# A change to a kernel

A Trainium2 kernel in raw Bass. Each change is traced through the code before it is run; then its result is given, and at the end why.

## The inputs

From the reference program:

~~~python
D_MODEL = 1024
BATCH = 1
SEQ = 512
DEPTH = 2
CTX_LEN = 256
GRID_W = 64
N_EVEN = (DEPTH + 1) // 2
N_ODD = DEPTH // 2
N_MOD = 9
D_FF = 2816
NORM_EPS = 1e-6
NEG_INF = -1e30
ROPE_BASE = 10000.0
NA_HEADS = 8
NA_HD = 64
NA_WIN_H = 8
NA_WIN_W = 16
NA_QB_W = 16
NA_KB_W = NA_QB_W + NA_WIN_W
NA_PROJ = 3 * NA_HEADS * NA_HD
DN_HEADS = 4
DN_DK = 128
DN_DV = 128
DN_CONV = 5
DN_CHUNK = 64
DN_QKV = DN_HEADS * (2 * DN_DK + DN_DV)
DN_PROJ = DN_QKV + DN_HEADS * DN_DV + 4 * DN_HEADS
EVEN_PROJ = NA_PROJ + DN_PROJ
EVEN_MIX_W = NA_HEADS * NA_HD + DN_HEADS * DN_DV
SWA_HEADS = 16
SWA_KV_HEADS = 4
SWA_HD = 64
SWA_WINDOW = 128
SWA_BLOCK = 128
ODD_PROJ = (SWA_HEADS + 2 * SWA_KV_HEADS) * SWA_HD
ODD_MIX_W = SWA_HEADS * SWA_HD
kernel_name = "hybrid_na_deltanet_swa_prefix_dit"
_drawn_inputs = setup_inputs
def setup_inputs(seed: int = 0) -> dict:
    key = jax.random.key(seed)
    ks = jax.random.split(key, 20)
    f32 = jnp.float32
    def nrm(k, shape, fan_in, gain=1.0):
        return jax.random.normal(k, shape, f32) * (gain * fan_in ** -0.5)
    dt = jnp.exp(jax.random.uniform(ks[14], (N_EVEN, 2, DN_HEADS), f32, math.log(1e-3), math.log(1e-1)))
    return {
        "x": jax.random.normal(ks[0], (BATCH, SEQ, D_MODEL), f32),
        "c": jax.random.normal(ks[1], (BATCH, D_MODEL), f32),
        "ctx": jax.random.normal(ks[2], (BATCH, CTX_LEN, D_MODEL), f32),
        "c_ctx": jax.random.normal(ks[3], (D_MODEL,), f32),
        "ada_w": nrm(ks[4], (DEPTH, D_MODEL, N_MOD * D_MODEL), D_MODEL, 0.5),
        "ada_b": 0.02 * jax.random.normal(ks[5], (DEPTH, N_MOD * D_MODEL), f32),
        "norm_g": 1.0 + 0.02 * jax.random.normal(ks[6], (DEPTH, 3, D_MODEL), f32),
        "ffn_w_up": nrm(ks[7], (DEPTH, 2, D_MODEL, 2 * D_FF), D_MODEL),
        "ffn_w_down": nrm(ks[8], (DEPTH, 2, D_FF, D_MODEL), D_FF),
        "even_w_in": nrm(ks[9], (N_EVEN, D_MODEL, EVEN_PROJ), D_MODEL),
        "even_w_out": nrm(ks[10], (N_EVEN, EVEN_MIX_W, D_MODEL), EVEN_MIX_W),
        "na_rpb": 0.1 * jax.random.normal(ks[11], (N_EVEN, NA_HEADS, 2 * NA_WIN_H - 1, 2 * NA_WIN_W - 1), f32),
        "dn_conv_w": nrm(ks[12], (N_EVEN, DN_CONV, DN_QKV), DN_CONV),
        "dn_a_log": jnp.log(jax.random.uniform(ks[13], (N_EVEN, 2, DN_HEADS), f32, 1.0, 16.0)),
        "dn_dt_bias": dt + jnp.log(-jnp.expm1(-dt)),
        "dn_norm_w": 1.0 + 0.02 * jax.random.normal(ks[15], (N_EVEN, DN_DV), f32),
        "odd_w_in": nrm(ks[16], (N_ODD, D_MODEL, ODD_PROJ), D_MODEL),
        "odd_w_out": nrm(ks[17], (N_ODD, ODD_MIX_W, D_MODEL), ODD_MIX_W),
        "swa_sink": jax.random.normal(ks[18], (N_ODD, SWA_HEADS), f32),
        "final_norm_g": 1.0 + 0.02 * jax.random.normal(ks[19], (D_MODEL,), f32),
    }
def setup_inputs(seed=0):
    import zlib
    import numpy as np
    out = dict(_drawn_inputs(seed))
    spreads = {}
    factors = {'norm_g': 7.243,
     'na_rpb': 23.609,
     'dn_norm_w': 8.0,
     'swa_sink': 8.0,
     'final_norm_g': 8.127}
    for name, (base, spread) in spreads.items():
        noise = np.random.default_rng([zlib.crc32(name.encode()), seed]).standard_normal(out[name].shape)
        drawn = base * np.exp(spread * noise) if base else spread * noise
        out[name] = __import__('jax').numpy.asarray(drawn.astype(out[name].dtype))
    for name, factor in factors.items():
        out[name] = (out[name] * factor).astype(out[name].dtype)
    return out
~~~

## The kernel

This version passes the check below. Parts that the changes do not touch are left out, as marked.

~~~python
import numpy as np
import concourse.bass as bass
from concourse import mybir
from contextlib import ExitStack
D = 1024
T_LAT, T_CTX = 512, 256
T = T_LAT + T_CTX
P = 128
KD = D // P
DEPTH = 2
N_MOD = 9
D_FF = 2816
# ... lines 13 to 16 left out
NA_HEADS, DN_HEADS, SWA_HEADS, SWA_KV = 8, 4, 16, 4
HD = 64
GRID_W, ROWS = 64, T_LAT // 64
NA_PROJ = 3 * NA_HEADS * HD
DN_QKV = DN_HEADS * 3 * P
CONV = 5
RAW_SLOTS, SPLIT_SLOTS = 4, 3
ADA_BUFS = 3
ADA_FIRST = KD
ADA_LAG = 4
RAW_LEAD = 2
FUSED = 3
# ... lines 29 to 35 stand in the diff
V_TILES = 9
LATE_NORMS = (0, 1, 2, 3, 4, 5)
TU = T + 2
AT = 512 - TU // 2 + 1
# ... lines 40 to 78 left out
SCAN = [[4, 5, 0, 1, 2, 3], [5, 4, 3, 2, 1, 0]]
# ... lines 80 to 152 left out
def build(nc, a, out, items):
    f32, f32r = mybir.dt.float32, mybir.dt.float32r
    ALU, ACT = mybir.AluOpType, mybir.ActivationFunctionType
    slots = weight_slots(items)
    slot_of = {x: n for n, (x, _, _) in enumerate(slots)}
    slot_at = np.concatenate([[0], np.cumsum([P * k * w for _, k, w in slots])]).tolist()
    number = {x: i for i, x in enumerate(items)}
# ... lines 160 to 185 left out
    late_items = [x for x in items if x[0] in ("gate", "up", "proj") and norm_of(x) in late_no]
# ... lines 187 to 190 left out
    fused, early = ahead[0], [x for x in late_items if norm_of(x) == 0][:EARLY]
    with ExitStack() as ctx:
        def sb(name, shape, dt=f32):
            return ctx.enter_context(nc.sbuf_tensor(name, shape, dt))
        def sem(name):
            return ctx.enter_context(nc.semaphore(name))
        h = sb("h", [P, KD, T])
        raw = [sb(f"raw{i}", [P, KD * P]) for i in range(RAW_SLOTS)]
        wh = [sb(f"wh{i}", [P, KD * P], f32r) for i in range(SPLIT_SLOTS)]
        wl = [sb(f"wl{i}", [P, KD * P], f32r) for i in range(SPLIT_SLOTS)]
        ada_w = [sb(f"ada_w{i}", [P, D]) for i in range(ADA_BUFS)]
        cb = sb("cb", [P, 2, D])
        ada_b = sb("ada_b", [P, DEPTH, N_MOD, KD])
        norm_g = sb("norm_g", [P, DEPTH * 3 + 1, KD])
        mod = sb("mod", [P, DEPTH, N_MOD, KD, 2])
        mean_w = sb("mean_w", [P, P])
        ones_w = sb("ones_w", [P, P])
        ident = sb("ident", [P, P])
        eps = sb("eps", [P, 1])
        rows = sb("rows", [P, 40])
        conv_w = sb("conv_w", [P, 12, CONV])
# ... lines 212 to 217 stand in the diff
        oss = sb("oss", [P, STEPS, 4])
        sink8 = sb("sink8", [P, 16])
        rpb_s = sb("rpb_s", [P, 63])
        smx, snb, sden, srec = (sb(n, [P, 56, 2]) for n in ("smx", "snb", "sden", "srec"))
        def region(name):
            guard = ExitStack()
            return guard, lambda n, shape, dt=f32: guard.enter_context(nc.sbuf_tensor(n, shape, dt))
        guard_u, ub = region("u")
# ... lines 226 to 234 stand in the diff
        al = fb("al", [P, KD, TU], f32r)
        sg = [fb(f"sg{i}", [P, TU]) for i in range(2)]
        af = [fb(f"af{i}", [P, TU]) for i in range(2)]
        ada_product = fb("ada_product", [P, D])
# ... lines 239 to 290 left out
        bias = [ada_w[i][:, :].rearrange("p (a k) -> p a k", a=2) for i in range(3)]
# ... lines 292 to 298 left out
        bias_final = nc.dram_tensor("bias_final", (3, 4, P, 4 * P), f32, kind="Internal").ap()
        bias_hbm = nc.dram_tensor("bias_hbm", (3, NA_HEADS, ROWS, 16, ROWS, 32), f32, kind="Internal").ap()
        psum = ctx.enter_context(nc.psum_tensor("psum", [P, 4096], f32))
# ... lines 302 to 308 stand in the diff
        start_product_done = sem("start_product_done")
        raw_loaded = [sem(f"raw_loaded{i}") for i in range(RAW_SLOTS)]
        start_loaded = [sem(f"start_loaded{i}") for i in range(ADA_FIRST)]
        ada_loaded = [sem(f"ada_loaded{i}") for i in range(ADA_BUFS)]
        ada_summed = sem("ada_summed")
        ada_biased = sem("ada_biased")
        hi_split, lo_split = sem("hi_split"), sem("lo_split")
        product_done = sem("product_done")
        eps_set = sem("eps_set")
        mod_ready = sem("mod_ready")
        squared, sq_summed, std_ready, rstd_ready = sem("squared"), sem("sq_summed"), sem("std_ready"), sem("rstd_ready")
        silu_done, glu_done, a_hi, a_lo = sem("silu_done"), sem("glu_done"), sem("a_hi"), sem("a_lo")
        h_updated = sem("h_updated")
        late_hi, late_lo, shift_hi, shift_lo = sem("late_hi"), sem("late_lo"), sem("shift_hi"), sem("shift_lo")
        ones_set, scaled, conv_biased, ab_biased = sem("ones_set"), sem("scaled"), sem("conv_biased"), sem("ab_biased")
        (conv_centre, conv_tap, convolved, staged, l2_squared, l2_std, l2_inv, l2_done, ab_read, gate_chain, gates_ready,
         cum_read, cum_scaled) = (sem(n) for n in
            "conv_centre conv_tap convolved staged l2_squared l2_std l2_inv l2_done ab_read gate_chain gates_ready cum_read cum_scaled".split())
        (dif_done, decay_ready, em_ready, eq_ready, lmat_done, a_ready, at_ready, qk_ready, x1_ready, y1_ready, n_ready, y_ready,
         x_ready, vb_ready, kd_ready, r_ready, qs_ready, vn_ready, s_ready, o_part, o_ready) = (sem("dn_" + n) for n in
            "dif_done decay_ready em_ready eq_ready lmat_done a_ready at_ready qk_ready x1_ready y1_ready n_ready y_ready x_ready vb_ready kd_ready r_ready qs_ready vn_ready s_ready o_part o_ready".split())
        (o_summed, o_std, o_inv, o_normed, dny_read, dny_hi, dny_lo) = (sem("dn_" + n) for n in
            "o_summed o_std o_inv o_normed y_read y_hi y_lo".split())
        z_loaded = [sem(f"z_loaded{j}") for j in range(len(zt))]
        rows_ready, rows_stored, rows_loaded = sem("rows_ready"), sem("rows_stored"), [sem(f"rows_loaded{d}") for d in range(2)]
        rotate_loaded = sem("rotate_loaded")
        masks_loaded, table_made, bias_made, nv_loaded, nqk_loaded, m8_loaded, rope_loaded = (sem(n) for n in
            "masks_loaded table_made bias_made nv_loaded nqk_loaded m8_loaded rope_loaded".split())
        bias_loaded = [sem(f"bias_loaded{i}") for i in range(3)]
        rpb_loaded, rpb_scaled, rpb_stored, bias_masked, bias_zeroed = (sem(n) for n in
            "rpb_loaded rpb_scaled rpb_stored bias_masked bias_zeroed".split())
        raw_bias_loaded = [sem(f"raw_bias_loaded{i}") for i in range(2)]
        bias_stored = [sem(f"bias_stored{i}") for i in range(2)]
        sink_scaled, sink_set, wmask_loaded = sem("sink_scaled"), sem("sink_set"), sem("wmask_loaded")
        (max_done, neg_max, exp_done, p0_normed, p1_normed, pt_act, pt_dve, inv_done, y_hi, y_lo, v_read, odd_read, rope_mul,
         rope_done) = (sem("at_" + n) for n in
            "max_done neg_max exp_done p0_normed p1_normed pt_act pt_dve inv_done y_hi y_lo v_read odd_read rope_mul rope_done".split())
        abs_done = sem("dn_abs_done")
        spilled_by = [sem(f"spilled_by{i}") for i in range(2)]
        out_ready, out_stored = sem("out_ready"), sem("out_stored")
# ... lines 349 to 358 left out
        def released(x):
            kind = x[0]
            n = no[kind][x] + 1
            if x in scaled_no:
                return [(scaled, scaled_no[x] + 1)]
# ... lines 364 to 370 stand in the diff
                return [(vb_ready, n)]
            if kind == "dnK":
# ... lines 373 to 418 left out
        tenants, before = {}, {}
        for x in items:
            banks = range(place[x][0], sum(place[x]))
            before[x] = list(dict.fromkeys(tenants[b] for b in banks if b in tenants))
            if x[0] == "O":
                mine = [y for y in before[x] if y[0] == "O" and (y[1] < 24) == (x[1] < 24)]
                if mine:
                    before[x] = [("O", 4 * group_of(x[1]) - 5)] if x[1] < 24 else [("O", 24 + 2 * (group_of(x[1]) - 6) - 3)]
                    before[x] = [y for y in before[x] if first_of_group(x[1]) and y in number and (y[1] < 24) == (x[1] < 24)]
                x = next(("O", u) for u in range(x[1], 56) if last_of_group(u))
            tenants.update({b: x for b in banks})
        def banks_of(x):
            return psum[:, 512 * place[x][0]:512 * sum(place[x])]
        def start_bank(k):
# ... lines 433 to 439 stand in the diff
            if x[0] == "norm":
                return [LAT] if x[1] >= 5 else [LAT, CTX]
            return [LAT] if x[:2] == ("out", 1) or x[:3] == ("proj", 1, "q") else [LAT, CTX]
        def x_before(*match):
            at = next(i for i, x in enumerate(items) if x[:len(match)] == match)
# ... lines 445 to 471 left out
        def out_tile(x):
            if x[0] == "gate":
                return sg[glu_no[x[1:]] % 2]
            if x[0] == "up":
                return af[glu_no[x[1:]] % 2]
            return sq[late_proj[x[1]].index(x) % 2]
# ... lines 478 to 508 left out
        def scores(x, a_):
            pair = banks_of(x)
# ... lines 511 to 585 left out
        def _(sp):
            weights_asked = [0]
            def load_raw(last):
                for n in range(weights_asked[0], min(last + 1, len(slots))):
                    _, k, w = slots[n]
                    if n >= RAW_SLOTS:
                        sp.wait_ge(lo_split, n - RAW_SLOTS + 1)
                    src = a["w"][slot_at[n]:slot_at[n + 1]].rearrange("(p c) -> p c", p=P)
                    sp.dma_start(raw[n % RAW_SLOTS][:, 0:k * w], src).then_inc(raw_loaded[n % RAW_SLOTS], 16)
                weights_asked[0] = max(weights_asked[0], last + 1)
            def load_start(k):
                src = a["scale_w"][PE_SCALES.index(k)] if k in PE_SCALES else a["ada_w"][0, 1, k]
                sp.dma_start(scale_w[k][:, :], src).then_inc(tile_loaded[k], 16)
                sp.dma_start(h[:, k, :], a["xT"][:, k, :]).then_inc(tile_loaded[k], 16)
            def load_ada_start(k):
                sp.dma_start(ada_start[k][:, :], a["ada_w"][ada_order[k]]).then_inc(start_loaded[k], 16)
# ... lines 602 to 606 left out
            sp.dma_start(cb[:, :, :].rearrange("p v d -> p (v d)"), a["c_rows"].to_broadcast([P, 2 * D])).then_inc(c_rows_loaded, 16)
# ... lines 608 to 610 left out
                load_ada_start(k)
            load_raw(FUSED)
            for dst, src in ((mean_w, "mean_w"), (ones_w, "ones_w"), (dn_w, "dn_w")):
# ... lines 614 to 627 stand in the diff
            def table(c):
                sp.dma_start(toeplitz[c], rpb8[:, :, 15 - c:63 - c]).then_inc(table_made, 16)
            def window(o, r, hd):
                sp.dma_start(bias_hbm[o, hd, r], toeplitz[:, hd, ROWS - 1 - r:2 * ROWS - 1 - r, 16 - 8 * o:48 - 8 * o]) \
                    .then_inc(bias_made, 16)
            def load_bias(u):
                jb, i = divmod(u, 4)
                sp.dma_start(bias[u % 3][:, :, 0:2 * P],
# ... lines 636 to 647 left out
            def load_rows(st, d):
                first = 8 * SCAN[d][st] + 4 * d
# ... lines 650 to 659 left out
            def load_ada(last):
                upto = ADA_FIRST + sum(len(plan[i]) for i in plan if i <= last)
                for n in range(asked[0], upto):
                    sp.wait_ge(ada_summed, on_dve(max(ADA_FIRST, n - ADA_BUFS + 1)))
                    sp.dma_start(ada_w[n % ADA_BUFS][:, :], a["ada_w"][ada_order[n]]).then_inc(ada_loaded[n % ADA_BUFS], 16)
                asked[0] = max(asked[0], upto)
            for x in items:
# ... lines 667 to 722 left out
                if x[0] == "proj" and x[1] == 0:
                    k = proj_order.index(x) - 12
                    if k == 0:
                        sp.wait_ge(bias_made, 16 * 3 * ROWS * NA_HEADS)
                        sp.wait_ge(ada_summed, on_dve(ADA_FIRST + sum(len(c) for i, c in plan.items() if i < number[x])))
                        sp.dma_start(ada_w[2][:, 0:6 * P], a["m8"]).then_inc(m8_loaded, 16)
# ... lines 729 to 741 left out
                if x == ("proj", 1, "k", 0):
                    sp.wait_ge(h_updated, res_no[x_before("proj", 1)] + 1)
                    for dst, src in ((rope_c, "rope_c"), (rope_s, "rope_s"), (rope_p, "rope_p")):
                        sp.dma_start(dst[:, :], a[src]).then_inc(rope_loaded, 16)
# ... lines 746 to 753 left out
        def _(pool):
            nc.gpsimd.memset(eps[:, :], EPS).then_inc(eps_set, 1)
            nc.gpsimd.memset(rstd[:, 0:1], 1.0).then_inc(ones_set, 1)
            nc.gpsimd.memset(rstd[:, TU - 1:TU], 1.0).then_inc(ones_set, 1)
            done = [FUSED]
            def split_up_to(n_slots):
                while done[0] < min(n_slots, len(slots)):
                    n = done[0]
# ... lines 762 to 769 stand in the diff
                nc.gpsimd.tensor_scalar(prob(u, 1), prob(u, 1), srec[:, u, 1:2], 1.0, ALU.mult, ALU.mult).then_inc(p1_normed, 1)
            for x in items:
                split_up_to(sum(number[y] <= number[x] + 2 for y, _, _ in slots))
# ... lines 773 to 792 left out
                elif x[0] == "proj" and x[1] == 0:
# ... lines 794 to 805 left out
                    if n == 13:
# ... lines 807 to 809 left out
                        for i in range(3):
                            nc.gpsimd.memset(bias[i][:, :, 2 * P:4 * P], 0.0).then_inc(bias_zeroed, 1)
# ... lines 812 to 827 left out
        def _(act):
            done = [0]
            def split_up_to(n_slots):
                while done[0] < min(n_slots, len(slots)):
# ... lines 832 to 840 stand in the diff
                k = KD * m + i
                if k >= 2:
                    act.wait_ge(sq_summed, k - 1)
                w = segs_of(norm_items[m])[-1][1]
                nc.scalar.activation(sq[i % 2][:, 0:w], h[:, i, 0:w], ACT.Square).then_inc(squared, 1)
            def norm_first(u):
                act.wait_ge(inv_done, u + 1)
                nc.scalar.activation(prob(u, 0), prob(u, 0), ACT.Copy, scale=srec[:, u, 0:1]).then_inc(p0_normed, 1)
# ... lines 849 to 856 left out
            def o_roots(first, last):
                act.wait_ge(o_summed, last)
# ... lines 859 to 866 left out
            def y_high(x):
                u = x[1]
                act.wait_ge(product_done, number[x] + 1)
                dst, src = y_target(uh if u < 24 else ah, u), y_source(group_bank(x), u)
# ... lines 871 to 877 left out
            def late_high(x, q):
                m, high = x[1], u_buffers(x[1])[0]
# ... lines 880 to 884 left out
                for v, (lo, hi) in enumerate((LAT, CTX)):
                    ins = nc.scalar.activation(high[:, q, u_cols(lo, hi)], h[:, q, lo:hi], ACT.Copy,
                                               scale=mod[:, m // 3, 3 * (m % 3) + 1, q, v:v + 1])
# ... lines 888 to 892 left out
            def finish_product(x):
                if x[0] == "proj" and x[1] == 0:
# ... lines 895 to 901 stand in the diff
                        ins = nc.scalar.activation(t, t, ACT.Silu, bias=b)
                    ins.then_inc(silu_done, 1)
                elif x[0] == "up":
                    g, c = glu_no[x[1:]], x[4]
                    act.wait_ge(glu_done, g + 1)
                    high = a_of(x)[0]
                    if lat_only(x):
                        ins = nc.scalar.activation(high[:, c, 0:T_LAT], parts[0][1], ACT.Copy)
# ... lines 910 to 956 left out
                else:
# ... lines 958 to 960 left out
                    if x[2] == "k":
                        _, t, b = parts[0]
                        nc.scalar.activation(sw_k[:, x[3], T_LAT:T], t, ACT.Identity, bias=b)
                    _, t, b = parts[-1]
                    to = rope_x[r % 2][:, :]
                    nc.scalar.activation(to, t, ACT.Identity, bias=b).then_inc(odd_read, 1)
            def gates():
# ... lines 968 to 973 left out
                nc.scalar.activation(sp_a[:, :, :], sp_e[:, :, :], ACT.Ln, bias=1.0).then_inc(gate_chain, 1)
                nc.scalar.activation(beta[:, :, :], ab[:, :, 8:16], ACT.Sigmoid).then_inc(gate_chain, 1)
            act.dma_start(c_cols[:, :, :], a["c_cols"]).then_inc(c_cols_loaded, 16)
            act.dma_start(ident[:, :], a["ident"]).then_inc(ident_loaded, 16)
# ... lines 978 to 981 left out
            for k in range(KD):
# ... lines 983 to 989 left out
                if k == 2:
                    act.wait_ge(c_rows_loaded, 16)
                    nc.scalar.activation(cb[:, :, :], cb[:, :, :], ACT.Silu).then_inc(c_rows_ready, 1)
            for x in items:
                i = number[x]
                split_up_to(sum(number[y] <= i + 2 for y, _, _ in slots))
                if x[0] == "norm":
                    m = norm_no[x]
                    last = segs_of(x)[-1][1]
                    act.wait_ge(product_done, i + 1)
                    if m:
                        act.wait_ge(rstd_ready, m)
                    if x == final:
                        nc.scalar.activation(std[:, 0:T_LAT // P], banks_of(x).rearrange("p (t c) -> p t c", c=512)[:, :, 0], ACT.Sqrt,
                                             bias=eps[:, :]).then_inc(std_ready, 1)
                        continue
                    nc.scalar.activation(std[:, 0:last], banks_of(x)[:, 0:last], ACT.Sqrt,
                                         bias=eps[:, :]).then_inc(std_ready, 1)
                    if x[1] in late_no and m:
# ... lines 1009 to 1017 stand in the diff
                    if x not in put_off and x not in early[:-1]:
                        finish_product(x)
                    if x == ("proj", 0, "nv", 0):
                        split_up_to(slot_of["proj", 0, "nv", 3] + 1)
                        gates()
                elif x[0] == "l2":
# ... lines 1024 to 1027 left out
                    nc.scalar.activation(l2_root, banks_of(x)[:, 0:T], ACT.Sqrt, bias=eps[:, :]).then_inc(l2_std, 1)
# ... lines 1029 to 1037 left out
                elif x[0] == "dnT":
                    act.wait_ge(product_done, i + 1)
                    nc.scalar.activation(dAT[work(x)][:, :, :], pair4(banks_of(x), 0), ACT.Copy).then_inc(at_ready, 1)
# ... lines 1041 to 1044 left out
                elif x[0] == "dnY":
                    d, k, b = x[2], x[3], work(x)
                    act.wait_ge(product_done, i + 1)
                    if k < LEVELS - 1:
                        nc.scalar.activation(dY[b][:, :, :], pair4(banks_of(x), 0), ACT.Copy).then_inc(y_ready, 1)
                    else:
                        nc.scalar.activation(dY[b][even_part[d], :, odd_part[d]], quarter(x)[even_part[d]], ACT.Copy).then_inc(y_ready, 1)
# ... lines 1052 to 1058 left out
                elif x[0] == "dnU":
                    act.wait_ge(product_done, i + 1)
                    nc.scalar.activation(dVn[work(x)][:, :, :], pair4(banks_of(x), 0), ACT.Copy).then_inc(vn_ready, 1)
# ... lines 1062 to 1085 left out
                elif x[0] == "PT":
                    u = x[1]
                    if x in pt_act_no:
# ... lines 1089 to 1091 left out
                        lo, hi = dve_tiles(u), 2 * width(u) // P
# ... lines 1093 to 1098 left out
                if x[0] in ("proj", "l2") and l2_after(x) is not None:
                    j = l2_after(x)
                    act.wait_ge(convolved, 12)
                    if j >= 2:
                        act.wait_ge(product_done, number[l2_items[j - 2]] + 1)
# ... lines 1104 to 1118 left out
                if x in dny_split_at:
                    j = dny_split_at[x]
                    act.wait_ge(product_done, number[("dnO", LAST, 1)] + 1)
                    act.wait_ge(dny_read, j + 1)
                    nc.scalar.activation(uh[:, 4:8, u_tile(DNY[j])], y_tile(DNY[j]), ACT.Copy).then_inc(dny_hi, 1)
# ... lines 1124 to 1132 left out
        def _(dve):
            def add_square(m, i):
# ... lines 1135 to 1139 left out
                else:
                    dve.wait_ge(sq_summed, k)
                    w = segs_of(norm_items[m])[-1][1]
                    nc.vector.tensor_tensor(sumsq[:, 0:w], sumsq[:, 0:w], sq[i % 2][:, 0:w], ALU.add).then_inc(sq_summed, 1)
            def shift_low(m):
                high, low = u_buffers(m)
                dve.wait_ge(shift_hi, late_no[m] + 1)
# ... lines 1147 to 1152 stand in the diff
                if m and q == 0:
                    shift_low(m)
                dve.wait_ge(late_hi, KD * late_no[m] + q + 1)
                for v, (lo, hi) in enumerate((LAT, CTX)):
                    cols = u_cols(lo, hi)
                    ins = nc.vector.scalar_tensor_tensor(out=low[:, q, cols], in0=h[:, q, lo:hi],
                                                         scalar=mod[:, m // 3, 3 * (m % 3) + 1, q, v:v + 1],
                                                         in1=high[:, q, cols].bitcast(f32), op0=ALU.mult, op1=ALU.subtract)
                ins.then_inc(late_lo, 1)
            def scale_product(x):
                dve.wait_ge(product_done, number[x] + 1)
                if x[0] == "up" and glu_no[x[1:]] >= 2:
                    dve.wait_ge(a_lo, glu_no[x[1:]] - 1)
                if x[0] == "proj" and late_proj[x[1]].index(x) >= 2:
# ... lines 1167 to 1169 left out
                    elif y[2] == "ab":
                        dve.wait_ge(product_done, number[("abt",)] + 1)
# ... lines 1172 to 1176 left out
                t, bank = out_tile(x)[rows_], banks_of(x)[rows_]
                if x in early:
                    nc.vector.tensor_tensor(t[:, 1:1 + T], bank[:, AT:AT + T], rstd[:, 1:1 + T], ALU.mult).then_inc(scaled, 1)
                elif lat_only(x):
                    nc.vector.tensor_tensor(t[:, 0:T_LAT + 2], bank[:, U_LAT - 1:TU], rstd[rows_, U_LAT - 1:TU], ALU.mult).then_inc(scaled, 1)
                else:
                    nc.vector.tensor_tensor(t[:, :], bank[:, AT:AT + TU], rstd[rows_, :], ALU.mult).then_inc(scaled, 1)
# ... lines 1184 to 1192 stand in the diff
                    if x in early:
                        copy_bias(x)
                parts = pieces(x)
                if x[0] == "up":
                    g, c = glu_no[x[1:]], x[4]
# ... lines 1198 to 1204 stand in the diff
                    ins.then_inc(glu_done, 1)
                    dve.wait_ge(a_hi, g + 1)
                    high, low = a_of(x)
                    if lat_only(x):
                        ins = nc.vector.tensor_tensor(low[:, c, 0:T_LAT], parts[0][1], high[:, c, 0:T_LAT].bitcast(f32),
                                                      ALU.subtract)
# ... lines 1211 to 1215 left out
            def conv_taps(c):
# ... lines 1217 to 1219 left out
                for n, j in enumerate((0, 1, 3, 4)):
# ... lines 1221 to 1223 left out
                    for (lo, hi), t, _ in pieces(proj_order[c]):
                        first, last = lo - min(sh, 0), hi - max(sh, 0)
# ... lines 1226 to 1229 left out
            def gates():
                dve.wait_ge(gate_chain, 5)
                nc.vector.scalar_tensor_tensor(out=decay[:, :, :], in0=ab[:, :, 0:8], scalar=0.0, in1=sp_a[:, :, :],
                                               op0=ALU.max, op1=ALU.add).then_inc(gate_chain, 1)
# ... lines 1234 to 1237 left out
            def start_gains(k):
                term = mod[:, 0, 1, k, :]
                if k in PE_SCALES:
                    dve.wait_ge(start_product_done, PE_SCALES.index(k) + 1)
                    term = start_bank(k)
                else:
                    dve.wait_ge(gain_summed, 2 * (k - sum(q < k for q in PE_SCALES)) + 2)
                nc.vector.tensor_scalar(mod[:, 0, 1, k, :], term, scale_one[:, k:k + 1], norm_g[:, 0, k:k + 1],
                                        ALU.add, ALU.mult).then_inc(start_gain, 1)
            def start_scale(k):
# ... lines 1248 to 1250 left out
                for v in range(2):
                    if n + v:
                        dve.wait_ge(gain_summed, n + v)
                    nc.vector.scalar_tensor_tensor(out=start_product[:, :], in0=scale_w[k][:, :], scalar=1.0, in1=cb[:, v, :],
                                                   op0=ALU.mult, op1=ALU.mult,
                                                   accum_out=mod[:, 0, 1, k, v:v + 1]).then_inc(gain_summed, 1)
            def low_split(n):
# ... lines 1258 to 1264 stand in the diff
                                        ALU.add).then_inc(start_shift, 1)
            def o_inverses(group, first, last):
                dve.wait_ge(o_std, group + 1)
                nc.vector.reciprocal(oss[:, first:last, :], oss[:, first:last, :]).then_inc(o_inv, 1)
                dve.wait_ge(o_inv, group + 1)
            def o_norms(first, last):
                for j in range(first, last):
                    oa = o_acc[:, DNY[j], :].rearrange("p (h e) -> p h e", e=P)
                    nc.vector.tensor_tensor(oa, oa, oss[:, j, :].unsqueeze(2).to_broadcast([P, 4, P]), ALU.mult).then_inc(o_normed, 1)
            def y_low(j):
                dve.wait_ge(dny_hi, j + 1)
                nc.vector.tensor_tensor(ul[:, 4:8, u_tile(DNY[j])], y_tile(DNY[j]), uh[:, 4:8, u_tile(DNY[j])].bitcast(f32),
                                        ALU.subtract).then_inc(dny_lo, 1)
            def a_matrix(x):
                d, n, tile, b = x[2], group(x), SCAN[x[2]][x[1]], work(x)
                dve.wait_ge(product_done, number[x] + 1)
# ... lines 1281 to 1287 left out
                nc.vector.tensor_tensor(dA[b][:, :, :], dA[b][:, :, :], ident[:, :].unsqueeze(1).to_broadcast([P, 4, P]),
                                        ALU.add).then_inc(a_ready, 1)
            def state_update(x):
                d, tile, n = x[2], SCAN[x[2]][x[1]], group(x)
                dve.wait_ge(product_done, number[x] + 1)
# ... lines 1293 to 1302 left out
            def output_add(x):
                d, st, tile, n, b = x[2], x[1], SCAN[x[2]][x[1]], group(x), work(x)
                oa = o_acc[:, tile, :].rearrange("p (h e) -> p h e", e=P)
                first = SCAN[1 - d].index(tile) > st or (SCAN[1 - d].index(tile) == st and d == 0)
                dve.wait_ge(product_done, number[x] + 1)
# ... lines 1308 to 1384 left out
            for x in items:
# ... lines 1386 to 1558 left out
                elif x[0] == "O" and last_of_group(x[1]):
                    u = x[1]
                    dve.wait_ge(y_hi, group_of(u) + 1)
                    high, low = (uh, ul) if u < 24 else (ah, al)
                    dst, src, hi = y_target(low, u), y_source(group_bank(x), u), y_target(high, u)
# ... lines 1564 to 1600 left out
                        ada_term(*c[:2])
        @block.tensor
        def _(pe):
# ... lines 1604 to 1612 stand in the diff
                n = slot_of[x]
                pe.wait_ge(lo_split, n + 1)
                for k in range(slots[n][1]):
                    if ready:
                        ready(k)
                    ins = dense_step(x, k, xh, xl)
                return ins
            def start_scale(k):
# ... lines 1621 to 1626 left out
                for q in range(KD):
                    ins = nc.tensor.matmul(start_bank(k), scale_w[k][:, P * q:P * q + P], c_cols[:, q, :],
                                           start=q == 0, stop=q == KD - 1)
                    if n == len(PE_SCALES) - 1 and q == 0:
                        ins.then_inc(product_done, 1)
# ... lines 1632 to 1643 stand in the diff
                i = number[x]
                pair = banks_of(x)
                for y in before[x]:
                    for signal in released(y):
                        pe.wait_ge(*signal)
                if x == ("start",):
                    start_scale(0)
                    start_scale(1)
                    for k in range(KD):
                        pe.wait_ge(late_lo, k + 1)
                        for y in fused:
                            if k == 0:
                                pe.wait_ge(lo_split, slot_of[y] + 1)
# ... lines 1657 to 1663 left out
                elif x[0] == "bias":
                    pass
                elif x in fused:
                    pass
# ... lines 1668 to 1673 stand in the diff
                        for t in range(T_LAT // P):
                            nc.tensor.matmul(pair[:, 512 * t:512 * t + 1], sumsq[:, P * t:P * t + P], mean_w[:, 0:1], start=True, stop=False)
                        pe.wait_ge(squared, KD * (norm_no[x] + 1))
                        for t in range(T_LAT // P):
                            ins = nc.tensor.matmul(pair[:, 512 * t:512 * t + 1], sq[(KD - 1) % 2][:, P * t:P * t + P], mean_w[:, 0:1],
# ... lines 1679 to 1691 left out
                elif x[0] == "abt":
                    pe.wait_ge(ab_biased, 1)
                    t_ab = out_tile(("proj", 0, "ab", 0))
                    for t in range(STEPS):
                        ins = nc.tensor.transpose(pair[:, 16 * t:16 * t + 16], t_ab[0:16, u_cols(P * t, P * t + P)], ident[0:16, 0:16])
                    ins.then_inc(product_done, 1)
                elif x in slot_of:
                    m = u_source(x)
# ... lines 1700 to 1707 stand in the diff
                        ready = lambda k: pe.wait_ge(late_lo, KD * late_no[m] + k + 1)
                    if x[0] == "down" and x[4] == 0:
                        first = glu_no[next(y for y in items if y[0] == "up" and y[1:4] == x[1:4])[1:]]
                        ready = lambda k: pe.wait_ge(a_lo, first + k + 1)
# ... lines 1712 to 1714 left out
                    src = a_of(x) if x[0] == "down" else u_of(x)
                    dense(x, *src, ready=ready).then_inc(product_done, 1)
# ... lines 1717 to 1833 left out
                elif x[0] == "vt":
                    if x[1] == 0:
                        pe.wait_ge(nv_loaded, 16 * 4)
                        for m in range(2 * x[2], min(2 * x[2] + 2, V_TILES)):
                            first = 64 * m if m < 7 else T_LAT + P * (m - 7)
# ... lines 1839 to 1901 left out
def mixer_weight(x, inputs):
    if x[0] == "proj" and x[1] == 0:
        w, i = inputs["even_w_in"][0], x[3]
        first = {"nq": 0, "nk": 512, "nv": 1024, "dq": NA_PROJ, "dk": NA_PROJ + 512, "dv": NA_PROJ + 1024,
                 "z": NA_PROJ + DN_QKV, "ab": NA_PROJ + DN_QKV + DN_HEADS * P}[x[2]]
        return w[:, first + P * i:first + (16 if x[2] == "ab" else P * i + P)]
    if x[0] == "proj":
# ... lines 1909 to 1911 left out
        first = SWA_HEADS * HD + (0 if x[2] == "k" else SWA_KV * HD)
# ... lines 1913 to 1983 left out
~~~

## The check

Each version is built for the chip and then run in the instruction-level simulator with its race detector on. The run must end, and the outputs must be finite and agree with the reference within bounds. A version can fail by a data race, a semaphore race, a deadlock, NaN or inf, wrong values, a read of memory that it has not written, or a refusal by the build. The simulator fills memory that was never written with NaN and refuses most reads of bytes that still belong to an earlier tile.

## Change 1, to the kernel above

~~~diff
--- before.py
+++ after.py
@@ -29,7 +29,7 @@
 EARLY = 6
 PE_SCALES = (0, 1, 2, 4, 6)
 CHUNKS_BEFORE_NORM, CHUNKS_BEFORE_FOURTH = 2, 5
-BIAS_AT = 6
+BIAS_AT = 4
 NEG = -1e30
 PT_LAG = 2
 PROBS = PT_LAG + 1
@@ -212,6 +212,7 @@
         dn_w = sb("dn_w", [P, 1])
         sq = [sb(f"sq{i}", [P, TU]) for i in range(2)]
         c_cols, scale_one = sb("c_cols", [P, KD, 2]), sb("scale_one", [P, KD])
+        shift_x = sb("shift_x", [P, KD, 4], f32r)
         sumsq = sb("sumsq", [P, T])
         std = sb("std", [P, T])
         rstd = sb("rstd", [P, TU])
@@ -226,9 +227,10 @@
         uh = ub("uh", [P, KD, TU], f32r)
         ul = ub("ul", [P, KD, TU], f32r)
         guard, tb = region("start")
+        start_wh = [tb(f"start_wh{i}", [P, KD * P], f32r) for i in range(FUSED)]
+        start_wl = [tb(f"start_wl{i}", [P, KD * P], f32r) for i in range(FUSED)]
         scale_w = [tb(f"scale_w{i}", [P, D]) for i in range(KD)]
-        ada_start = [tb(f"ada_start{i}", [P, D]) for i in range(4)] + ada_w[0:2] + scale_w[EARLY:]
-        early_w = scale_w[0:EARLY]
+        ada_start = [tb(f"ada_start{i}", [P, D]) for i in range(2)] + ada_w[0:2] + scale_w[0:4]
         guard.close()
         guard, fb = region("ffn")
         ah = fb("ah", [P, KD, TU], f32r)
@@ -302,7 +304,7 @@
         ident_loaded, const_loaded = sem("ident_loaded"), sem("const_loaded")
         c_cols_loaded, c_rows_loaded, c_rows_ready, terms_loaded = (sem(n) for n in
             "c_cols_loaded c_rows_loaded c_rows_ready terms_loaded".split())
-        early_loaded, bias_copied, gain_summed = sem("early_loaded"), sem("bias_copied"), sem("gain_summed")
+        bias_copied, gain_summed = sem("bias_copied"), sem("gain_summed")
         tile_loaded = [sem(f"tile_loaded{i}") for i in range(KD)]
         c_cols_ready, scale_one_set, start_gain, start_shift = (sem(n) for n in
             "c_cols_ready scale_one_set start_gain start_shift".split())
@@ -364,7 +366,7 @@
             if kind == "start":
                 return [(start_gain, KD)]
             if kind == "bias":
-                return [(bias_copied, EARLY)]
+                return [(bias_copied, 2 * EARLY)]
             if kind in RESIDUAL:
                 return [(h_updated, res_no[x] + 1)]
             if kind == "dnV" and x[1] == LAST:
@@ -433,7 +435,11 @@
             b = PE_SCALES.index(k) % 2
             return banks_of(("start",))[:, 512 * b:512 * b + 2]
         def bias_columns(x):
-            return banks_of(("bias",))[:, 2 * early.index(x):2 * early.index(x) + 2]
+            return banks_of(("bias",))[:, 4 * early.index(x):4 * early.index(x) + 4]
+        def high_weight(n):
+            return start_wh[n] if n < FUSED else wh[n % SPLIT_SLOTS]
+        def low_weight(n):
+            return start_wl[n] if n < FUSED else wl[n % SPLIT_SLOTS]
         def segs_of(x):
             if x[0] in ("gate", "up", "down"):
                 return segments(x[1], x[2])
@@ -614,14 +620,10 @@
                 sp.dma_start(dst[:, :], a[src]).then_inc(const_loaded, 16)
             sp.dma_start(rows[:, :], a["rows"].to_broadcast([P, 40])).then_inc(const_loaded, 16)
             sp.dma_start(conv_w[:, :, :], a["conv_w"]).then_inc(const_loaded, 16)
-            for k in range(2, EARLY):
+            for k in range(2, 4):
                 load_ada_start(k)
-            sp.wait_ge(start_gain, EARLY)
-            for n, x in enumerate(early):
-                src = a["w"][slot_at[slot_of[x]]:slot_at[slot_of[x] + 1]].rearrange("(p c) -> p c", p=P)
-                sp.dma_start(early_w[n][:, :], src).then_inc(early_loaded, 16)
-            sp.wait_ge(start_gain, KD)
-            for k in range(EARLY, KD):
+            sp.wait_ge(start_gain, 4)
+            for k in range(4, KD):
                 load_ada_start(k)
             sp.dma_start(rpb_s[0:120, :], a["rpb"]).then_inc(rpb_loaded, 16)
             windows = [(o, r, hd) for o in range(3) for r in range(ROWS) for hd in range(NA_HEADS)]
@@ -762,8 +764,8 @@
                     _, k, w = slots[n]
                     pool.wait_ge(lo_split, n)
                     pool.wait_ge(hi_split, n + 1)
-                    nc.gpsimd.tensor_tensor(wl[n % SPLIT_SLOTS][:, 0:k * w], raw[n % RAW_SLOTS][:, 0:k * w],
-                                            wh[n % SPLIT_SLOTS][:, 0:k * w].bitcast(f32), ALU.subtract).then_inc(lo_split, 1)
+                    nc.gpsimd.tensor_tensor(low_weight(n)[:, 0:k * w], raw[n % RAW_SLOTS][:, 0:k * w],
+                                            high_weight(n)[:, 0:k * w].bitcast(f32), ALU.subtract).then_inc(lo_split, 1)
                     done[0] += 1
             def norm_second(u):
                 pool.wait_ge(inv_done, u + 1)
@@ -832,9 +834,10 @@
                     n = done[0]
                     _, k, w = slots[n]
                     act.wait_ge(raw_loaded[n % RAW_SLOTS], 16 * (n // RAW_SLOTS + 1))
-                    if n >= SPLIT_SLOTS:
-                        act.wait_ge(product_done, number[slots[n - SPLIT_SLOTS][0]] + 1)
-                    nc.scalar.activation(wh[n % SPLIT_SLOTS][:, 0:k * w], raw[n % RAW_SLOTS][:, 0:k * w],
+                    if n >= FUSED + SPLIT_SLOTS:
+                        y = slots[n - SPLIT_SLOTS][0]
+                        act.wait_ge(product_done, number[("bias",) if y in early[FUSED:-1] else y] + 1)
+                    nc.scalar.activation(high_weight(n)[:, 0:k * w], raw[n % RAW_SLOTS][:, 0:k * w],
                                          ACT.Copy).then_inc(hi_split, 1)
                     done[0] += 1
             def square(m, i):
@@ -895,7 +898,7 @@
                     conv_silu(proj_order.index(x) - 2)
                 act.wait_ge(scaled, scaled_no[x] + 1)
                 if x in early:
-                    act.wait_ge(bias_copied, early.index(x) + 1)
+                    act.wait_ge(bias_copied, 2 * early.index(x) + 2)
                 parts = pieces(x)
                 if x[0] == "gate":
                     for seg, t, b in parts:
@@ -1009,9 +1012,11 @@
                         for y in ahead[x[1]]:
                             finish_product(y)
                 elif x[0] == "bias":
-                    split_up_to(EARLY + 2)
                     act.wait_ge(start_shift, 1)
+                    for v in range(2):
+                        nc.scalar.activation(shift_x[:, :, 1 - v], mod[:, 0, 0, :, v], ACT.Copy)
                     shift_high(0, uh)
+                    split_up_to(EARLY + 1)
                     for y in early[:-1]:
                         finish_product(y)
                 elif x in scaled_no:
@@ -1147,6 +1152,9 @@
                 for v, col in ((0, TU - 1), (1, 0)):
                     ins = nc.vector.tensor_tensor(low[:, :, col], mod[:, m // 3, 3 * (m % 3), :, v],
                                                   high[:, :, col].bitcast(f32), ALU.subtract)
+                if m == 0:
+                    for v in range(2):
+                        ins = nc.vector.tensor_tensor(shift_x[:, :, 3 - v], mod[:, 0, 0, :, v], shift_x[:, :, 1 - v].bitcast(f32), ALU.subtract)
                 ins.then_inc(shift_lo, 1)
             def late_low(x, q):
                 m, (high, low) = x[1], u_buffers(x[1])
@@ -1184,9 +1192,10 @@
             def copy_bias(x):
                 dve.wait_ge(product_done, number[("bias",)] + 1)
                 dve.wait_ge(scaled, scaled_no[x] + 1)
-                t, columns = out_tile(x), bias_columns(x)
-                nc.vector.tensor_copy(t[:, 0:1], columns[:, 1:2])
-                nc.vector.tensor_copy(t[:, TU - 1:TU], columns[:, 0:1]).then_inc(bias_copied, 1)
+                ends, columns, n = out_tile(x)[:, 0:TU:TU - 1], bias_columns(x), 2 * early.index(x)
+                nc.vector.tensor_copy(ends, columns[:, 0:2]).then_inc(bias_copied, 1)
+                dve.wait_ge(bias_copied, n + 1)
+                nc.vector.tensor_tensor(ends, columns[:, 2:4], ends, ALU.add).then_inc(bias_copied, 1)
             def finish_product(x):
                 if x not in early[:FUSED + 1]:
                     scale_product(x)
@@ -1198,7 +1207,7 @@
                     dve.wait_ge(scaled, scaled_no[x] + 1)
                     dve.wait_ge(silu_done, g + 1)
                     if x in early:
-                        dve.wait_ge(bias_copied, early.index(x) + 1)
+                        dve.wait_ge(bias_copied, 2 * early.index(x) + 2)
                     gate = [t for _, t, _ in pieces(("gate",) + x[1:])]
                     for (_, t, b), sg_part in zip(parts, gate):
                         ins = nc.vector.scalar_tensor_tensor(out=t, in0=t, scalar=b, in1=sg_part, op0=ALU.add, op1=ALU.mult)
@@ -1258,7 +1267,7 @@
                 dve.wait_ge(hi_split, n + 1)
                 if n:
                     dve.wait_ge(lo_split, n)
-                nc.vector.tensor_tensor(wl[n][:, :], raw[n][:, :], wh[n][:, :].bitcast(f32), ALU.subtract).then_inc(lo_split, 1)
+                nc.vector.tensor_tensor(low_weight(n)[:, :], raw[n][:, :], high_weight(n)[:, :].bitcast(f32), ALU.subtract).then_inc(lo_split, 1)
             def start_shifts():
                 dve.wait_ge(ada_summed, on_dve(ADA_FIRST))
                 nc.vector.tensor_tensor(mod[:, 0, 0, :, :], mod[:, 0, 0, :, :], ada_b[:, 0, 0, :].unsqueeze(2).to_broadcast([P, KD, 2]),
@@ -1604,9 +1613,10 @@
             def dense_step(x, k, xh, xl):
                 n, pair = slot_of[x], banks_of(x)
                 K, w = slots[n][1:]
-                for wt, xt, first, last in ((wh, xh, k == 0, False), (wh, xl, False, False), (wl, xh, False, k == K - 1)):
+                high, low = high_weight(n), low_weight(n)
+                for wt, xt, first, last in ((high, xh, k == 0, False), (high, xl, False, False), (low, xh, False, k == K - 1)):
                     for lo, hi, cols in moving(x):
-                        ins = nc.tensor.matmul(pair[0:w, lo:hi], wt[n % SPLIT_SLOTS][:, k * w:(k + 1) * w],
+                        ins = nc.tensor.matmul(pair[0:w, lo:hi], wt[:, k * w:(k + 1) * w],
                                                xt[:, k, cols], start=first, stop=last)
                 return ins
             def dense(x, xh, xl, ready=None):
@@ -1632,12 +1642,13 @@
                 ins.then_inc(start_product_done, 1)
             def early_biases():
                 pe.wait_ge(scaled, scaled_no[early[FUSED]] + 1)
-                pe.wait_ge(early_loaded, 16 * EARLY)
-                pe.wait_ge(start_shift, 1)
-                for n, y in enumerate(early):
+                pe.wait_ge(shift_lo, 1)
+                for y in early:
+                    n, bank = slot_of[y], bias_columns(y)
                     for k in range(KD):
-                        ins = nc.tensor.matmul(bias_columns(y), early_w[n][:, P * k:P * k + P], mod[:, 0, 0, k, :],
-                                               start=k == 0, stop=k == KD - 1)
+                        nc.tensor.matmul(bank, high_weight(n)[:, P * k:P * k + P], shift_x[:, k, :], start=k == 0, stop=False)
+                        ins = nc.tensor.matmul(bank[:, 0:2], low_weight(n)[:, P * k:P * k + P], shift_x[:, k, 0:2],
+                                               start=False, stop=k == KD - 1)
                 ins.then_inc(product_done, 1)
             fresh_norm = [-1]
             for x in items:
@@ -1668,6 +1679,7 @@
                 elif x[0] == "norm":
                     if x[1] == 0:
                         pe.wait_ge(const_loaded, CONSTS)
+                        pe.wait_ge(ident_loaded, 16)
                         pe.wait_ge(ident_loaded, 16)
                     if x == final:
                         pe.wait_ge(sq_summed, KD * (norm_no[x] + 1) - 1)
@@ -1700,8 +1712,6 @@
                     ready = None
                     if x == early[-1]:
                         ready = lambda k: early_biases() if k == BIAS_AT else None
-                    if x == late_items[EARLY]:
-                        pe.wait_ge(shift_lo, 1)
                     if x[0] in ("gate", "up", "proj") and fresh_norm[0] != m:
                         fresh_norm[0] = m
                         pe.wait_ge(shift_lo, late_no[m] + 1)
~~~

### Trace

1. Hunks in order:
- `BIAS_AT` goes from 6 to 4.
- `shift_x` [P, 8, 4] f32r is added.
- The start region gains `start_wh`/`start_wl`; `ada_start` becomes two own tiles, `ada_w[0:2]` and `scale_w[0:4]`; `early_w` goes.
- `early_loaded` goes.
- The release of "bias" becomes `2 * EARLY`.
- `bias_columns` becomes 4 wide; `high_weight`/`low_weight` are added.
- SP drops the `early_w` loads and waits `start_gain` 4.
- Pool's low split and ACT's high split go through the helpers; ACT's slot wait changes.
- The `bias_copied` waits become `2 * index + 2`.
- ACT's bias item fills `shift_x` and moves `split_up_to` behind `shift_high(0, uh)`.
- DVE's `shift_low` fills `shift_x` columns 2 and 3.
- `copy_bias` becomes a copy and an add.
- `low_split` and `dense_step` use the helpers.
- `early_biases` waits `shift_lo` and uses split weights.
- A second `ident_loaded` wait appears in norm 0.
- The `shift_lo` wait at `late_items[EARLY]` goes.

2. Space and overlay. The start region is 6 × 4096 + 8 × 4096 + 2 × 4096 = 65536 bytes. The ffn region is at least 24640 × 2 + 4 × 3080 + 4096 = 65696 bytes. The region's peak does not rise; `shift_x` adds 128 bytes outside it.
The overlay does change: by these offsets `sg0` at 49280 lies on `scale_w[6]`, and `ada_product`, at about 61600, lies on `ada_start[1]` (61440 to 65536). `sg0` is written after norm 0, and the fused products read gains from all eight scale tiles before that. Whether a start term writes `ada_product` while `ada_start[1]` is still due depends on left-out lines; this stays open.

3. SP reloads. `sp.wait_ge(start_gain, 4)` precedes loads of `ada_start[4..7]`, that is `scale_w[0..3]`. `start_gains(k)` waits `start_product_done` for k = 0, 1, 2, and `gain_summed` 2 × (3 − 3) + 2 = 2 for k = 3. With gains in rising k, four gains mean that the four tiles have been read. Loads 2 and 3 go into `ada_w[0:2]`, as before.

4. Columns and arithmetic. ACT puts v = 0 in column 1 and v = 1 in column 0; DVE puts the low parts in 3 and 2. The removed copy put v = 1 at column 0 of the tile and v = 0 at TU − 1. `0:TU:TU - 1` names columns 0 and 769, so the order agrees. High weight times four columns, plus low weight times two, then columns 0:2 plus 2:4, gives the three-term product. Only one add input is in PSUM, as the Trainium skill's PSUM page requires of VectorE.

5. Accumulation bits. For each y, `start=k == 0` writes all four columns, later matmuls have start=False, and a group ends before the next opens. A later start clears bits, not data, so finished columns survive. The bank holds 24 columns. This closes.

6. `bias_copied` counts. For index 0 the copy brings 1, the add waits 1 and brings 2; for index 5 the last add brings 12. The consumers wait 2 to 12, and the release wants 12. The add's own read of `ends` is ordered by the wait of n + 1.

7. `shift_x` visibility. ACT issues two copies and then `shift_high`, whose increment DVE awaits through `shift_hi`. The Trainium skill gives ScalarE a strict FIFO queue, so the two copies precede. PE reads `shift_x` after `shift_lo` 1, carried by DVE's last write.

8. Weight slots. Slots 0 to 2 live in `start_wh`, and slots 3, 4, 5 in `wh[0]`, `wh[1]`, `wh[2]`. Slot 6 reuses `wh[0]`. The condition `n >= FUSED + SPLIT_SLOTS` holds at 6, and `slots[3]` is `early[3]`, a member of `early[FUSED:-1]`, so ACT waits `product_done >= number[("bias",)] + 1`. That protects `early[3]`'s weight until the bias matmuls have read it. Slot 7 has the same wait through `early[4]`; slot 8 waits on `early[5]`.

9. Question: does ACT meet slot 6's wait before it has issued what the bias matmuls need? They need `pe.wait_ge(shift_lo, 1)`. DVE's `shift_low(0)` waits `shift_hi` 1, and the only call shown for that is `shift_high(0, uh)` in ACT's bias branch. The branch's own `split_up_to(EARLY + 1)` stands behind that call and is harmless there. But the loop over items opens every item with `split_up_to(sum(number[y] <= i + 2 for y, _, _ in slots))`, ahead of the branch.

10. Position of the bias item, b. `product_done` is one counter read as `number[x] + 1`. PE increments it for bias inside `early[5]`'s dense, at k = 4, after `early[4]` and just before `early[5]`'s own increment. The counts therefore force `early[4]` below b and `early[5]` at b + 1. Norm 0 must also be below b, since `early_biases` waits `scaled` of `early[3]`, which needs rstd.
The item at b + 2 follows `early[5]` inside the first FFN. The next gate/up items come before any down, so it is `late_items[EARLY]`, which is slot 6. The item builder is left out; this is inferred from the counter.

11. Running ACT there. At `early[4]` the sum counts numbers up to b + 1: six slots, done = 6. At bias the sum counts up to b + 2: seven slots. The loop takes n = 6 and waits `product_done >= b + 1`. PE is then in `early[5]` after k = 0 to 3, with `product_done` = b, waiting for `shift_lo`. DVE waits for `shift_hi`. ACT cannot reach `shift_high(0, uh)`. In the old code this same split waited only for `early[3]`'s product, and the bias matmuls waited `start_shift`, which ACT does not produce; so the cycle is new.

12. Remaining places. The second `ident_loaded` wait repeats a satisfied wait. The dropped `shift_lo` wait at `late_items[EARLY]` is covered by the wait inside `early[5]`. Pool would merely stall at `hi_split` 7.

13. Weighing. The ring ACT (slot 6) to PE bias to DVE `shift_low` to ACT holds on every schedule if slot 6 is at b + 2. The `ada_product` overlay is only possible. The run is expected to stop in a deadlock; the remaining doubt is the unseen item order.

Verdict before the run: it deadlocks (chance of passing: 24 in 100).

### Result

The version deadlocked.

~~~text
DeadlockException: Deadlock detected!
simulate(): machine quiescent with 50 timeline(s) still parked — deadlock:
  core 0 I-10372: parked on SemWait { wait: SyncWait { sync_type: semaphore, id: 155, ant_name: Some("shift_lo"), wait_mode: sem_ge_imm, wait_value: Some(1), wait_reg: None }, receive_overhead_ns: 29 }
  core 0 I-10389
~~~

## Trying a fix

Step 11 found the ring: I-10372, parked on `shift_lo` at 1, matches the wait in `early_biases`. The message is cut after I-10389. ACT's loop-top split at the bias item must not demand slot 6; the branch's `split_up_to(EARLY + 1)`, behind `shift_high(0, uh)`, already supplies it.

~~~diff
--- before.py
+++ after.py
@@ -996,5 +996,6 @@
             for x in items:
                 i = number[x]
-                split_up_to(sum(number[y] <= i + 2 for y, _, _ in slots))
+                if x[0] != "bias":
+                    split_up_to(sum(number[y] <= i + 2 for y, _, _ in slots))
                 if x[0] == "norm":
                     m = norm_no[x]
~~~

ACT reaches `shift_high(0, uh)` with six slots split, so `shift_low(0)` can raise `shift_lo`, the bias matmuls can finish, and slot 6's wait then passes. `early[5]` has its weight from the split at the item before. Two risks remain: DVE's left-out loop may place `shift_low(0)` behind a wait for the bias product, and the new overlay of `ada_start[0:2]` with `af` and `ada_product` may race. The ring itself should be gone. Chance of passing: 66 in 100.

The patched version passed the check.

The run confirms that holding slot 6's split back at the bias item ends the deadlock; the patched version was not run on a chip. The patch cures the fault and gives up neither an overlap nor a part of the change, since the branch's own split still fills slot 6. That PE's parked wait is the one in `early_biases`, and that six slots are split by then, rest on left-out lines. The repeated `pe.wait_ge(ident_loaded, 16)` could go.

## Why change 1 failed

The deciding rule is the code's own wait order: an engine must not wait, ahead of a signal in its own queue, for a product that needs this signal.

The unchanged loop split was safe in the passing kernel: slot 6 waited only for `early[3]`'s product, and PE waited `start_shift`, which DVE makes.

A chip would hang too (not run); the Trainium skill's hang page lists unsatisfiable semaphore waits as a cause.

The trace in hindsight. The forecast was right, for the right cause: step 11, prepared by steps 9 and 10, decided it. One side claim in step 3 is false: "Loads 2 and 3 go into `ada_w[0:2]`, as before". Before, `ada_start` held four own tiles first, so loads 2 and 3 went to own tiles and `ada_w[0:2]` took loads 4 and 5.

Step 10's place for slot 6 (b + 2) and step 11's count of six rest on the left-out item builder; the deadlock and the repair bear them out. Step 2's open doubt about `ada_product` over `ada_start[1]` named no fault firmly; the patched version keeps that overlay and the simulator accepts it.

To carry over. When a slot-reuse wait is moved to a later product, or that product comes to need a new signal, find every place on that engine that can reach this wait and check that none precedes, in its queue, the signal that the product needs.
